# A change to a kernel

A Trainium2 kernel in raw Bass for eight cores. Each change is traced through the code before it is run; then its result is given, and at the end why.

## The inputs

From the reference program:

~~~python
D_MODEL = 1024
BATCH = 4
SEQ = 4096
DEPTH = 1
DEC_BATCH = 16
DEC_SEQ = 16
PAST_LEN = 4096
CHUNK = 64
D_MIX = D_MODEL
D_POOL = D_MIX // 2
D_CONV = D_MIX - D_POOL
POOL_WINDOWS = (2, 4, 8, 16)
N_POOL_GROUPS = len(POOL_WINDOWS)
POOL_GROUP = D_POOL // N_POOL_GROUPS
POOL_HIST = max(POOL_WINDOWS) - 1
CONV_WIDTH = 31
CONV_HIST = CONV_WIDTH - 1
D_IN = 2 * D_POOL + 3 * D_CONV
RMS_EPS = 1e-6
LN_EPS = 1e-5
kernel_name = "hymba_pool_conformer_stream"
def setup_inputs(seed: int = 0) -> dict:
    key = jax.random.key(seed)
    ks = jax.random.split(key, 16)
    f32 = jnp.float32
    nrm = lambda k, s: jax.random.normal(k, s, f32)
    return {
        'x_prompt': nrm(ks[0], (BATCH, SEQ, D_MODEL)),
        'x_sample': nrm(ks[1], (DEC_BATCH, DEC_SEQ, D_MODEL)),
        'cache_pool': nrm(ks[2], (DEPTH, DEC_BATCH, POOL_HIST, D_POOL)),
        'cache_conv': 0.5 * nrm(ks[3], (DEPTH, DEC_BATCH, CONV_HIST, D_CONV)),
        'norm_g': 1.0 + 0.05 * nrm(ks[4], (DEPTH, D_MODEL)),
        'w_in': nrm(ks[5], (DEPTH, D_MODEL, D_IN)) * D_MODEL ** -0.5,
        'pool_mix': nrm(ks[6], (DEPTH, N_POOL_GROUPS, POOL_GROUP, POOL_GROUP)) * POOL_GROUP ** -0.5,
        'pool_scale': 1.0 + 0.1 * nrm(ks[7], (DEPTH, D_POOL)),
        'dw_w': nrm(ks[8], (DEPTH, CONV_WIDTH, D_CONV)) * CONV_WIDTH ** -0.5,
        'dw_b': 0.02 * nrm(ks[9], (DEPTH, D_CONV)),
        'ln_g': 1.0 + 0.05 * nrm(ks[10], (DEPTH, D_CONV)),
        'ln_b': 0.02 * nrm(ks[11], (DEPTH, D_CONV)),
        'pw_w': nrm(ks[12], (DEPTH, D_CONV, D_CONV)) * D_CONV ** -0.5,
        'pw_b': 0.02 * nrm(ks[13], (DEPTH, D_CONV)),
        'w_out': nrm(ks[14], (DEPTH, D_MIX, D_MODEL)) * D_MIX ** -0.5,
        'final_g': 1.0 + 0.05 * nrm(ks[15], (D_MODEL,)),
    }
~~~

## The kernel

This version passes the check below. Parts that the changes do not touch are left out, as marked.

~~~python
import functools
from contextlib import ExitStack
import numpy as np
import concourse.bass as bass
import concourse.mybir as mybir
from concourse.bass_utils import run_bass_kernel_spmd
F32 = mybir.dt.float32
BF16 = mybir.dt.bfloat16
ALU = mybir.AluOpType
AF = mybir.ActivationFunctionType
class Sched:
    def __init__(self, nc):
        self.nc = nc
        self.ops = []
        self.last_w = {}
        self.readers = {}
        self.last_dma = {}
        self.cur_batch = {}
        self.batch_last = {}
        self.over = []
    def op(self, eng, fn, reads=(), writes=(), dma=None, batch=None):
        idx = len(self.ops)
        deps = set()
        for k in reads:
            if k in self.last_w:
                deps.add(self.last_w[k])
        for k in writes:
            if k in self.last_w:
                deps.add(self.last_w[k])
            deps.update(self.readers.get(k, ()))
            if k not in self.last_w:
                for new, olds in self.over:
                    if k.startswith(new):
                        for old in olds:
                            if old in self.last_w:
                                deps.add(self.last_w[old])
                            deps.update(self.readers.get(old, ()))
        same_batch = (batch is not None and self.cur_batch.get(dma) == batch)
        if dma is not None and dma in self.last_dma and not same_batch:
            deps.add(self.last_dma[dma])
        deps.discard(idx)
        self.ops.append(dict(eng=eng, fn=fn, deps=deps, dma=dma, batch=batch))
        if batch is not None:
            self.cur_batch[dma] = batch
            self.batch_last[(dma, batch)] = idx
        if dma is not None:
            self.last_dma[dma] = idx
        for k in writes:
            self.last_w[k] = idx
            self.readers[k] = set()
        for k in reads:
            self.readers.setdefault(k, set()).add(idx)
        return idx
    def emit(self, stack):
        nc = self.nc
        engs = {'pe': nc.tensor, 'act': nc.scalar, 'dve': nc.vector,
                'pool': nc.gpsimd, 'sp': nc.sync}
        ops = self.ops
        pos = {}
        cnt = {}
        for i, o in enumerate(ops):
            st = ('dma', o['dma']) if o['dma'] is not None else o['eng']
            o['stream'] = st
            cnt[st] = cnt.get(st, 0) + 1
            pos[i] = cnt[st]
        waited = {}
        signal = set()
        for i, o in enumerate(ops):
            need = {}
            for d in o['deps']:
                if ops[d]['batch'] is not None:
                    if o['batch'] == ops[d]['batch'] and o['dma'] == ops[d]['dma']:
                        continue
                    d = self.batch_last[(ops[d]['dma'], ops[d]['batch'])]
                sd = ops[d]['stream']
                if sd == 'pe' and o['eng'] == 'pe' and o['dma'] is None:
                    continue
                if sd not in need or pos[d] > pos[need[sd]]:
                    need[sd] = d
            w = []
            for sd, d in need.items():
                key = (o['eng'], sd)
                if waited.get(key, 0) < pos[d]:
                    waited[key] = pos[d]
                    w.append(d)
                    signal.add(d)
            o['waits'] = w
        val = {}
        run = {}
        for i, o in enumerate(ops):
            st = o['stream']
            if isinstance(st, tuple):
# ... lines 93 to 98 left out
        for st in cnt:
            nm = ('d_' + st[1]) if isinstance(st, tuple) else ('e_' + st)
            sems[st] = stack.enter_context(nc.semaphore(nm))
        nwait = 0
        for i, o in enumerate(ops):
            e = engs[o['eng']]
            ws = list(o['waits'])
            attach = ws.pop() if (ws and o['fn'] is not None) else None
            for d in ws:
                e.wait_ge(sems[ops[d]['stream']], val[d])
                nwait += 1
            if o['fn'] is None:
                continue
            ins = o['fn'](e)
            if attach is not None:
                ins._wait_ge(sems[ops[attach]['stream']], val[attach])
            st = o['stream']
# ... lines 116 to 120 left out
NPH = 16
NQ = 4
TAU = 128
VT = 130
UT = 129
WINS = (2, 4, 8, 16)
NTAP = 31
NG = 64
GCH = 8
NCHUNK = 8
EPS_RMS = 1e-6
EPS_LN = 1e-5
NPP = 153
NHG = 4
NXA = 8
def build_program():
    nc = bass.Bass("TRN2", target_bir_lowering=False)
    def din(name, shape):
        return nc.dram_tensor(name, list(shape), F32, kind="ExternalInput").ap()
    def dout(name, shape):
        return nc.dram_tensor(name, list(shape), F32, kind="ExternalOutput").ap()
# ... lines 142 to 154 left out
    id_d = din("ident", (128, 128))
    yp_d = dout("yp", (2048, 1024))
    ys_d = dout("ys", (32, 1024))
    sp_pool_d = dout("sp_pool", (15, 512))
# ... lines 159 to 161 left out
    vd_d = nc.dram_tensor("vdram", [NQ, 512, 4 * VT], BF16, kind="Internal").ap()
    base = (nc.sbuf_base + 63) // 64 * 64
    top = nc.sbuf_usable_end
    with ExitStack() as st:
        def at(off, name, shape, dt):
            n = 1
            for s_ in shape[1:]:
                n *= s_
            n *= 2 if dt == BF16 else 4
            off = (off + 31) // 32 * 32
            assert base + off + n <= top, (name, base + off + n, top)
            return nc.alloc_sbuf_tensor_at(name, list(shape), dt, offset=base + off), off + n
# ... lines 174 to 176 left out
        WIN, o = at(o, "WIN", (128, 20, 1024), BF16)
        WOUT, z = at(z_win, "WOUT", (128, 8, 1024), BF16)
        PWW, z = at(z, "PWW", (128, 4, 512), BF16)
        DWB, z = at(z, "DWB", (128, 512), F32)
# ... lines 181 to 183 left out
        STG = {}
        for i, m in enumerate((8, 9, 10, 11)):
            STG[m], z = at(16384 + 4096 * i, "STG%d" % m, (128, 1024), F32)
        for i, m in enumerate((0, 4, 1, 5)):
            STG[m], z = at(z_win + 24576 + 4096 * i, "STG%d" % m, (128, 1024), F32)
        for i, m in enumerate((2, 6, 3, 7)):
            STG[m], z = at(z_vs + 4096 * i, "STG%d" % m, (128, 1024), F32)
        MIXC = [None, None]
        MIXC[0], z = at(z_vs, "MIXC0", (128, 4, 512), BF16)
        MIXC[1], z = at(z, "MIXC1", (128, 4, 512), BF16)
        assert z <= o
        z_u = o
        U, o = at(o, "U", (128, 4, NPH, UT), F32)
        CO, z = at(z_u, "CO", (128, NPH, 512), F32)
        assert z <= o
        z_a = o
        XA = []
# ... lines 201 to 203 left out
        HG = []
# ... lines 205 to 212 left out
        PSB, o = at(o, "PSB", (128, 2, 32), F32)
        PL, z = at(z_a, "PL", (128, 4, NPH, TAU), BF16)
        z_p = z
        PA, z = at(z, "PA", (128, NPH, UT), F32)
        PB, z = at(z, "PB", (128, NPH, UT), F32)
        o = max(o, z)
        SGC = [None, None]
# ... lines 220 to 223 left out
        VST = [None, None]
        VST[0], o = at(o, "VST0", (128, 4, 4, VT), BF16)
        VST[1], o = at(o, "VST1", (128, 4, 4, VT), BF16)
        TH = [None, None]
        TH[0], o = at(o, "TH0", (128, 512), F32)
        TH[1], o = at(o, "TH1", (128, 512), F32)
        SGP = [None] * 4
# ... lines 231 to 239 left out
        WT = [None, None, None]
        for k in range(3):
            WT[k], o = at(o, "WT%d" % k, (128, 24, 128), BF16)
        WTAB = [None, None]
# ... lines 244 to 249 left out
        XR = [None] * 4
        z = z_w
        for k in range(4):
            XR[k], z = at(z, "XR%d" % k, (128, 1024), F32)
        o = max(o, z)
        GB, o = at(o, "GB", (128, 1024), F32)
        STA, o = at(o, "STA", (64, 512), F32)
        STB, o = at(o, "STB", (64, 512), F32)
        FGB, z = at(z_win + 24576, "FGB", (128, 1024), F32)
        ID32, o = at(o, "ID32", (128, 128), F32)
        IDB, o = at(o, "IDB", (128, 128), BF16)
        PP, o = at(o, "PP", (128, NPP), F32)
        o = (o + 31) // 32 * 32
        NEGH, o = at(o, "NEGH", (128, 4), F32)
        STAT, o = at(o, "STAT", (128, 72), F32)
        BNS, o = at(o, "BNS", (128, 17, 6), F32)
        MV, o = at(o, "MV", (128, 17, 2), F32)
# ... lines 267 to 288 left out
        PSB_ = [st.enter_context(nc.psum_tensor("PS%d" % s, [128, 512], F32)) for s in range(8)]
        PSH = [p.bitcast(BF16)[:] for p in PSB_]
        S = Sched(nc)
# ... lines 292 to 295 left out
        k_v = ['VST%dc%d' % (s, c) for s in range(2) for c in range(4)] + ['VST0h', 'VST1h', 'TH0', 'TH1']
        k_w = ['WT%d_%d' % (s, j) for s in range(3) for j in range(8)] + ['WTAB0', 'WTAB1']
        k_v0 = ['VST0c%d' % c for c in range(4)] + ['VST0h']
        k_v1 = ['VST1c%d' % c for c in range(4)] + ['VST1h']
# ... lines 300 to 306 left out
        for new, olds in (
                ('WOUT', k_win), ('PWW', k_win), ('DWB', k_win),
                ('MIXC', ['VS%d' % q for q in range(4)]), ('CO', k_u),
                ('PL', k_a), ('PA', k_a), ('PB', k_a), ('SGC', ['PA', 'PB']),
                ('SGP0', ['TH0']), ('SGP1', ['TH1']), ('SGP2', k_v0), ('SGP3', k_v0),
                ('LNOT', k_v0 + ['SGP2', 'SGP3']), ('LNZH', k_v0 + k_v1), ('XR', k_w),
                ('WT', ['XA%d' % k for k in range(4, NXA)]),
                ('FGB', ['WIN12']),
                ('JUNKB', k_h0),
                ('MIXCH', k_h0), ('THLNO', k_h0), ('T16', [])):
            S.over.append((new, olds))
        held = set()
        cnt = dict(ps=0, hg=0, th=0, sgp=0, lt=0)
        def psum():
            while cnt['ps'] % 8 in held:
                cnt['ps'] += 1
            i = cnt['ps'] % 8
            cnt['ps'] += 1
            return i, 'PS%d' % i
        def r3(ap, a):
            return ap.rearrange("p (a b) -> p a b", a=a)
        def load(dst, src, key, chan, eng='sp', extra=()):
            S.op(eng, lambda e: e.dma_start(out=dst, in_=src), writes=[key] + list(extra), dma=chan)
        def act(out, in_, func, reads, writes, **kw):
            S.op('act', lambda e: e.activation(out=out, in_=in_, func=func, **kw), reads=reads, writes=writes)
        def tt(out, a, b, op, reads, writes, eng='dve'):
            S.op(eng, lambda e: e.tensor_tensor(out=out, in0=a, in1=b, op=op), reads=reads, writes=writes)
        def ts(out, a, s1, op0, reads, writes, s2=None, op1=None, eng='dve'):
            if op1 is None:
                S.op(eng, lambda e: e.tensor_scalar(out=out, in0=a, scalar1=s1, scalar2=None, op0=op0),
                     reads=reads, writes=writes)
            else:
                S.op(eng, lambda e: e.tensor_scalar(out=out, in0=a, scalar1=s1, scalar2=s2, op0=op0, op1=op1),
                     reads=reads, writes=writes)
        def stt(out, a, s, b, op0, op1, reads, writes):
            S.op('dve', lambda e: e.scalar_tensor_tensor(out=out, in0=a, scalar=s, in1=b, op0=op0, op1=op1),
                 reads=reads, writes=writes)
        def mm(out, lhsT, rhs, start, stop, reads, writes):
            S.op('pe', lambda e: e.matmul(out, lhsT=lhsT, rhs=rhs, start=start, stop=stop),
                 reads=reads, writes=writes)
        def tr(out, in_, ident, reads, writes):
            S.op('pe', lambda e: e.transpose(out=out, in_=in_, identity=ident), reads=reads, writes=writes)
        MU, MVB, MVA, MGP, MGC = 8, 0, 4, 12, 16
        wkey = {}
        def load_win(lo, hi, chan):
            for m in range(lo, hi):
                wkey[m] = 'WIN%d' % lo
            S.op('pool', lambda e: e.dma_start(out=WIN[:, lo:hi, :],
                                               in_=win_d[:, lo:hi].rearrange("p m k c -> p m (k c)")),
                 writes=['WIN%d' % lo], dma=chan)
        def stage_win(m, eng):
            load(STG[m][:], win_d[:, m].rearrange("p k c -> p (k c)"), 'STG%d' % m, 'w%d' % m, eng)
        def cast_win(m, eng):
            wkey[m] = 'WIN%d' % m
            S.op(eng, lambda e: e.tensor_copy(out=WIN[:, m, :], in_=STG[m][:]), reads=['STG%d' % m],
                 writes=['WIN%d' % m])
        def wk(m, k):
            return WIN[:, m, k * 128:(k + 1) * 128]
        xt_d = xp_d.rearrange("(t p) d -> p t d", p=NPH)
        def load_x(p, eng='sp'):
            s = p % NXA
            load(XA[s][:], xt_d[p], 'XA%d' % s, 'xa%d' % s, eng)
        def gain():
            S.op('dve', lambda e: e.memset(ONE[:], 1.0), writes=['ONE'])
            for hf in range(2):
                b, bk = psum()
                mm(PSB_[b][:], ONE[:], XH[0:1, hf * 512:(hf + 1) * 512], True, True, ['ONE', 'GROW'], [bk])
                S.op('dve', lambda e, b=b, hf=hf: e.tensor_copy(out=GB[:, hf * 512:(hf + 1) * 512], in_=PSB_[b][:]),
                     reads=[bk], writes=['GB'])
        hg_of = {}
        def stat(i, kind):
            c = i * 4 + kind
            return STAT[:, c:c + 1], 'ST%d' % c
        def rms(i, xt, xk, a, npart, junk, junkk):
            ss, ssk = stat(i, a)
            rs, rsk = stat(i, a + 1)
            S.op('act', lambda e: e.activation(out=junk, in_=xt, func=AF.Square, scale=1.0 / 32.0,
                                               accum_out=ss[0:npart, :]),
                 reads=[xk, 'STAT'], writes=[ssk, junkk])
            ts(ss[0:npart, :], ss[0:npart, :], EPS_RMS, ALU.add, [ssk], [ssk])
            tt(rs[0:npart, :], ss[0:npart, :], NEGH[0:npart, 0:1], ALU.pow, [ssk, 'NEGH', 'STAT'], [rsk], eng='pool')
            return rs, rsk
        def pre(p):
            n = 64 if p == 'h' else 128
            i = 16 if p == 'h' else p
            xt = XH[0:64, :] if p == 'h' else XA[p % NXA][:]
            xk = 'XH' if p == 'h' else 'XA%d' % (p % NXA)
            h = cnt['hg'] % NHG
            cnt['hg'] += 1
            rs, rsk = rms(i, xt, xk, 0, n, HG[h][0:n, :], 'HG%d' % h)
            hg_of[p] = h
            stt(HG[h][0:n, :], xt, rs[0:n, :], GB[0:n, :], ALU.mult, ALU.mult, [xk, rsk, 'GB'], ['HG%d' % h])
        def trans(p):
            n = 64 if p == 'h' else 128
            h = hg_of[p]
            b, bk = psum()
            for k in range(8):
                tr(PSH[b][:, k * n:(k + 1) * n], HG[h][0:n, k * 128:(k + 1) * 128], IDB[0:n, 0:n],
                   ['HG%d' % h, 'IDB'], [bk])
            if p == 'h':
                act(HTH[:], r3(PSH[b][:, 0:512], 8), AF.Copy, [bk], ['HTH'])
            else:
                q, pq = p // 4, p % 4
                act(HT[:, q, :, pq * 128:(pq + 1) * 128], r3(PSH[b], 8), AF.Copy, [bk], ['HT%d' % p])
        def proj(q, m):
            b, bk = psum()
            if q == 'h':
                n = 64 if m < 12 else 32
                for k in range(8):
                    mm(PSB_[b][:, 0:n], wk(m, k), HTH[:, k, 0:n], k == 0, k == 7, [wkey[m], 'HTH'], [bk])
            else:
                hk = ['HT%d' % (4 * q + j) for j in range(4)]
                for k in range(8):
                    mm(PSB_[b][:], wk(m, k), HT[:, q, k, :], k == 0, k == 7, [wkey[m]] + hk, [bk])
            return PSB_[b], bk
        def u_unit(q, c):
            acc, bk = proj(q, MU + c)
            if q == 'h':
                act(US[:, c, :, 16:32], r3(acc[:, 0:32], 2), AF.Copy, [bk], ['USn%d' % c])
                act(U[:, c, :, 0:1], acc[:, 32:64].rearrange("p (a b) -> p a b", b=2)[:, :, 1:2], AF.Copy,
                    [bk], ['U%dh' % c])
            else:
                act(U[:, c, 4 * q:4 * q + 4, 1:UT], r3(acc[:], 4), AF.Copy, [bk], ['U%dq%d' % (c, q)])
        def u_tiles(q):
            bs = [psum() for _ in range(4)]
            held.update(b for b, _ in bs)
            def tile(j, cs=(0, 1, 2, 3)):
                for c in cs:
                    for k in range(8):
                        mm(PSB_[bs[c][0]][:, j * 128:(j + 1) * 128], wk(MU + c, k),
                           HT[:, q, k, j * 128:(j + 1) * 128], k == 0, k == 7, [wkey[MU + c], 'HT%d' % (4 * q + j)],
                           [bs[c][1]])
            def out():
                for c in range(4):
                    act(U[:, c, 4 * q:4 * q + 4, 1:UT], r3(PSB_[bs[c][0]][:], 4), AF.Copy, [bs[c][1]],
                        ['U%dq%d' % (c, q)])
                    held.discard(bs[c][0])
            return tile, out
        def v_unit(q, c):
            acc, bk = proj(q, MVB + c)
            if q == 'h':
                act(THH[:, c, :], acc[:, 0:64], AF.Tanh, [bk], ['THH%d' % c], scale=0.5)
                acc2, bk2 = proj(q, MVA + c)
                stt(VS32[:, c, :, 32:48], r3(THH[:, c, 0:32], 2), 1.0, r3(acc2[:, 0:32], 2), ALU.add, ALU.mult,
                    [bk2, 'THH%d' % c], ['VSn%d' % c])
                stt(VH[:, c, :, :], THH[:, c, 32:64].rearrange("p (a b) -> p a b", b=2), 1.0,
                    acc2[:, 32:64].rearrange("p (a b) -> p a b", b=2), ALU.add, ALU.mult,
                    [bk2, 'THH%d' % c], ['VH%d' % c])
                return
            t = cnt['th'] % 2
            cnt['th'] += 1
            act(TH[t][:], acc[:], AF.Tanh, [bk], ['TH%d' % t], scale=0.5)
            acc2, bk2 = proj(q, MVA + c)
            s = q % 2
            th3, ac3 = r3(TH[t][:], 4), r3(acc2[:], 4)
            stt(VST[s][:, c, :, 2:VT], th3, 1.0, ac3, ALU.add, ALU.mult, [bk2, 'TH%d' % t], ['VST%dc%d' % (s, c)])
            v32 = V32T[:, c, :].rearrange("p (t a) -> p a t", t=2)[:, 4 * q:4 * q + 4, :]
            stt(v32, th3[:, :, 126:128], 1.0, ac3[:, :, 126:128], ALU.add, ALU.mult,
                [bk2, 'TH%d' % t], ['V32T%d_%d' % (q, c)])
        def v_halo(q):
            s = q % 2
            S.op('pool', lambda e: e.tensor_copy(out=VST[s][:, :, :, 0:2], in_=VH[:, :, 4 * q:4 * q + 4, :]),
                 reads=['VH%d' % c for c in range(4)], writes=['VST%dh' % s])
        def v_shuffle(q):
            s = q % 2
            S.op('sp', lambda e: e.dma_start(
                out=vd_d[q].rearrange("(c p) x -> p c x", p=128), in_=VST[s][:].rearrange("p c a x -> p c (a x)")),
                reads=['VST%dc%d' % (s, c) for c in range(4)] + ['VST%dh' % s], writes=['VD%d' % q], dma='vw%d' % s)
            S.op('sp', lambda e: e.dma_start(
                out=VS[32 * q:32 * q + 32, :, :],
                in_=vd_d[q].rearrange("(g j) (a x) -> (j a) g x", j=8, a=4)),
                reads=['VD%d' % q], writes=['VS%d' % q], dma='vr%d' % s)
        def add(out, a, b, rd, wr):
            tt(out, a, b, ALU.add, rd, wr)
        def pool_init():
            for t, k in ((PA, 'PA'), (PB, 'PB')):
                S.op('dve', lambda e, t=t: e.memset(t[:, :, 0:1], 0.0), writes=[k])
        def pool_group(c):
# ... lines 485 to 490 left out
            def level(dst, dk, src, sk, k):
                add(dst[:, k:16, :], src[:, k:16, :], src[:, 0:16 - k, :], sk, [dk])
                add(dst[:, 0:k, 1:UT], src[:, 0:k, 1:UT], src[:, 16 - k:16, 0:TAU], sk, [dk])
            def last(src, sk):
                stt(PL[:, c, :, :], src[:, :, 1:UT], 1.0 / WINS[c], u3[:, :, 1:UT], ALU.mult, ALU.subtract,
                    sk + uk, ['PL%d' % c])
                tt(T16[:], src[:, :, 1:2].rearrange("p a b -> p (a b)"), INV[:, c, :], ALU.mult,
                   sk + ['INV%d' % c], ['T16'])
                tt(PL[:, c, :, 0:1].rearrange("p a b -> p (a b)"), T16[:],
                   u3[:, :, 1:2].rearrange("p a b -> p (a b)"), ALU.subtract, ['T16'] + uk, ['PL%d' % c])
            n = 0
            while k < WINS[c]:
# ... lines 503 to 509 left out
        def pool_sample():
            for m, w in enumerate(WINS):
                uk = ['USn%d' % m, 'USh%d' % m]
                us = US[:, m]
# ... lines 514 to 516 left out
                n = 0
                lo = 16 - (w - 1)
                while k < w:
                    dst, dk = bufs[n % 2]
                    n += 1
                    lo += k
                    add(dst[:, :, lo:32], src[:, :, lo:32], src[:, :, lo - k:32 - k], sk, [dk])
                    src, sk = dst, [dk]
                    k *= 2
                assert lo == 16
                stt(r3(PLS[:, m, :], 2), src[:, :, 16:32], 1.0 / w, us[:, :, 16:32], ALU.mult, ALU.subtract,
                    sk + uk, ['PLS%d' % m])
        def gp_unit(q, c):
            acc, bk = proj(q, MGP + c)
            b, pk = psum()
            if q == 'h':
                act(SGPH[:, c, :], acc[:, 0:32], AF.Silu, [bk], ['SGPH%d' % c])
                mm(PSB_[b][:, 0:32], PMW[:, c, :], PLS[:, c, :], True, True, ['PMW', 'PLS%d' % c], [pk])
                stt(MIXPH[:, c, :], PSB_[b][:, 0:32], PP[:, c:c + 1], SGPH[:, c, :], ALU.mult, ALU.mult,
                    [pk, 'PP', 'SGPH%d' % c], ['MIXPH%d' % c])
                return
            s = cnt['sgp'] % 4
            cnt['sgp'] += 1
            act(SGP[s][:], acc[:], AF.Silu, [bk], ['SGP%d' % s])
            plq = PL[:, c, 4 * q:4 * q + 4, :].rearrange("p a b -> p (a b)")
            mm(PSB_[b][:], PMW[:, c, :], plq, True, True, ['PMW', 'PL%d' % c], [pk])
            stt(plq, PSB_[b][:], PP[:, c:c + 1], SGP[s][:], ALU.mult, ALU.mult,
                [pk, 'PP', 'SGP%d' % s], ['MIXP%d_%d' % (q, c)])
        def load_wt(ch):
            load(WTAB[ch % 2][:].rearrange("p a b -> p (a b)"), wt_d[:, ch, :], 'WTAB%d' % (ch % 2),
                 'wtab%d' % (ch % 2))
        def build_wt(ch):
            s = ch % 3
            for j in range(8):
                act(WT[s][:, :, j * 16:(j + 1) * 16], WTAB[ch % 2][:], AF.Copy, ['PP', 'WTAB%d' % (ch % 2)],
                    ['WT%d_%d' % (s, j)], scale=PP[:, 13 + j:14 + j])
            if ch + 2 < NCHUNK:
                load_wt(ch + 2)
        vsk = ['VS%d' % q for q in range(4)]
        def conv_chunk(ch):
            s = ch % 3
            for hf in range(2):
                b, bk = psum()
                for gl in range(4):
                    g = ch * 8 + hf * 4 + gl
                    for bb in range(3):
                        mm(PSB_[b][:, gl * 128:(gl + 1) * 128], VS[:, g, 2 - bb:2 - bb + 128],
                           WT[s][:, (hf * 4 + gl) * 3 + bb, :], bb == 0, bb == 2,
                           vsk + ['WT%d_%d' % (s, j) for j in range(8)], [bk])
                c0 = (ch * 8 + hf * 4) * 8
                tt(CO[:, :, c0:c0 + 32], PSB_[b][:].rearrange("p (c t) -> p t c", t=16),
                   DWB[:, c0:c0 + 32].unsqueeze(1).to_broadcast([128, 16, 32]),
                   ALU.add, [bk, 'DWB'], ['CO%d_%d' % (ch, hf)])
        cok = ['CO%d_%d' % (ch, hf) for ch in range(8) for hf in range(2)]
        def conv_sample(cs):
            for c in cs:
                dw = PP[:, 21 + 31 * c:21 + 31 * c + 31]
                for s in range(2):
                    row = VS32[:, c, s, 2:33]
                    win = bass.AP(row.tensor, row.offset, [list(row.ap[0]), [1, 16], [1, NTAP]])
                    tt(PRODS[:, s], win, dw.unsqueeze(1).to_broadcast([128, 16, NTAP]), ALU.mult,
                       ['VSn%d' % c, 'VSh%d' % c, 'PP'], ['PRS'])
                S.op('dve', lambda e, c=c: e.tensor_reduce(
                    out=COS[:, c, :], in_=PRODS[:].rearrange("p s t k -> p (s t) k"),
                    axis=mybir.AxisListType.X, op=ALU.add),
                    reads=['PRS'], writes=['CS%d' % c])
                ts(COS[:, c, :], COS[:, c, :], 0.5, ALU.mult, ['CS%d' % c, 'PP'], ['CS%d' % c],
                   s2=PP[:, 4 + c:5 + c], op1=ALU.add)
        def ln_stats(q):
            for p in range(4 * q, 4 * q + 4):
                S.op('dve', lambda e, p=p: e.bn_stats(out=BNS[:, p, :], in_=CO[:, p, :]),
                     reads=cok, writes=['BNS%d' % p])
            for p in range(4 * q, 4 * q + 4):
                S.op('dve', lambda e, p=p: e.bn_aggr(out=MV[:, p, :], in_=BNS[:, p, :]),
                     reads=['BNS%d' % p], writes=['MV%d' % q])
            ln_rs(4 * q, 4, 128, 'MV%d' % q, 'RLN%d' % q, 'NMR%d' % q)
        def ln_rs(i, w, n, mk, rk, nk):
            rs, nm = RLN[0:n, i:i + w], NMR[0:n, i:i + w]
            ts(rs, MV[0:n, i:i + w, 1:2].rearrange("p a b -> p (a b)"), EPS_LN, ALU.add, [mk], [rk])
            tt(rs, rs, NEGH[0:n, 0:w], ALU.pow, [rk, 'NEGH'], [rk], eng='pool')
            stt(nm, MV[0:n, i:i + w, 0:1].rearrange("p a b -> p (a b)"), -1.0, rs, ALU.mult, ALU.mult, [mk, rk], [nk])
        def ln_apply_p(q, pq):
            p = 4 * q + pq
            act(CO[:, p, :], CO[:, p, :], AF.Identity, cok + ['RLN%d' % q, 'NMR%d' % q], ['CZ%d' % p],
                scale=RLN[:, p:p + 1], bias=NMR[:, p:p + 1])
        def ln_apply(q):
            for pq in range(4):
                ln_apply_p(q, pq)
        def lno_trans(q):
            for c in range(4):
                b, bk = psum()
                for pq in range(4):
                    tr(PSB_[b][:, pq * 128:(pq + 1) * 128], CO[:, 4 * q + pq, c * 128:(c + 1) * 128], ID32[:],
                       ['CZ%d' % (4 * q + pq), 'ID32'], [bk])
                act(LNOT[:, c, :], PSB_[b][:], AF.Silu, [bk, 'PP'], ['LNOT%d' % c],
                    scale=PP[:, 145 + c:146 + c], bias=PP[:, 149 + c:150 + c])
        def ln_h():
            b, bk = psum()
            for c in range(4):
                tr(PSB_[b][0:32, c * 128:(c + 1) * 128], COS[:, c, :], ID32[:], ['CS%d' % c, 'ID32'], [bk])
            S.op('dve', lambda e: e.bn_stats(out=BNS[0:32, 16, :], in_=PSB_[b][0:32, :]), reads=[bk], writes=['BNS16'])
            S.op('dve', lambda e: e.bn_aggr(out=MV[0:32, 16, :], in_=BNS[0:32, 16, :]), reads=['BNS16'],
                 writes=['MVh'])
            ln_rs(16, 1, 32, 'MVh', 'RLNh', 'NMRh')
            act(LNZH[:], PSB_[b][0:32, :], AF.Identity, [bk, 'RLNh', 'NMRh'], ['LNZH'],
                scale=RLN[0:32, 16:17], bias=NMR[0:32, 16:17])
        def lno_trans_h():
            b, bk = psum()
            for c in range(4):
                tr(PSB_[b][:, c * 32:(c + 1) * 32], LNZH[:, c * 128:(c + 1) * 128], ID32[0:32, 0:32],
                   ['LNZH', 'ID32'], [bk])
            for c in range(4):
                act(LNOTH[:, c, :], PSB_[b][:, c * 32:(c + 1) * 32], AF.Silu, [bk, 'PP'], ['THLNO'],
                    scale=PP[:, 145 + c:146 + c], bias=PP[:, 149 + c:150 + c])
        def pw(q):
            s = q if q == 'h' else q % 2
            n = 32 if q == 'h' else 512
            src = LNOTH if q == 'h' else LNOT
            for m in range(4):
                b, bk = psum()
                for c in range(4):
                    mm(PSB_[b][:, 0:n], PWW[:, c, m * 128:(m + 1) * 128], src[:, c, 0:n], c == 0, c == 3,
                       ['PWW', 'THLNO' if q == 'h' else 'LNOT%d' % c], [bk])
                dst = MIXCH[:, m, :] if q == 'h' else MIXC[s][:, m, :]
                sg = SGCH[:, m, :] if q == 'h' else SGC[s][:, m, :]
                stt(dst, PSB_[b][:, 0:n], PP[:, 8 + m:9 + m], sg, ALU.add, ALU.mult,
                    [bk, 'PP', ('SGCH_%d' % m if q == 'h' else 'SGC%s_%d' % (s, m))], [('MIXCH_%d' % m if q == 'h' else 'MIXC%s_%d' % (s, m))] )
        def gc_unit(q, m):
            acc, bk = proj(q, MGC + m)
            if q == 'h':
                act(SGCH[:, m, :], acc[:, 0:32], AF.Silu, [bk], ['SGCH_%d' % m])
            else:
                act(SGC[q % 2][:, m, :], acc[:], AF.Silu, [bk], ['SGC%d_%d' % (q % 2, m)])
        def load_xr(p):
            s = p % 4
            load(XR[s][:], xt_d[p], 'XR%d' % s, 'xr%d' % s, 'sp')
        def out_mm(p, nh):
            b, bk = psum()
            n = 32 if p == 'h' else 128
            for e_ in range(8):
                if p == 'h':
                    lh = MIXPH[:, e_, :] if e_ < 4 else MIXCH[:, e_ - 4, :]
                    lk = 'MIXPH%d' % e_ if e_ < 4 else 'MIXCH_%d' % (e_ - 4)
                else:
                    q, pq = p // 4, p % 4
                    if e_ < 4:
                        lh, lk = PL[:, e_, p, :], 'MIXP%d_%d' % (q, e_)
                    else:
                        lh, lk = MIXC[q % 2][:, e_ - 4, pq * 128:(pq + 1) * 128], 'MIXC%d_%d' % (q % 2, e_ - 4)
                mm(PSB_[b][0:n, :], lh, WOUT[:, e_, nh * 512:(nh + 1) * 512], e_ == 0, e_ == 7, [lk, 'WOUT'], [bk])
            xr, xk = (XH[0:32, :], 'XH') if p == 'h' else (XR[p % 4][:], 'XR%d' % (p % 4))
            tt(xr[:, nh * 512:(nh + 1) * 512], PSB_[b][0:n, :], xr[:, nh * 512:(nh + 1) * 512], ALU.add,
               [bk, xk], [xk])
        def fin(p):
            n = 32 if p == 'h' else 128
            i = 16 if p == 'h' else p
            xr, xk = (XH[0:32, :], 'XH') if p == 'h' else (XR[p % 4][:], 'XR%d' % (p % 4))
            return rms(i, xr, xk, 2, n, JUNKB[0:n, :], 'JUNKB')
        def fin2(p, rs, rsk):
            n = 32 if p == 'h' else 128
            xr, xk = (XH[0:32, :], 'XH') if p == 'h' else (XR[p % 4][:], 'XR%d' % (p % 4))
            stt(xr, xr, rs[0:n, :], FGB[0:n, :], ALU.mult, ALU.mult, [xk, rsk, 'FGB'], [xk])
            if p == 'h':
                S.op('sp', lambda e: e.dma_start(out=ys_d, in_=xr), reads=[xk], writes=['o_ys'], dma='st_s')
            else:
                S.op('sp', lambda e: e.dma_start(
                    out=yp_d.rearrange("(t p) d -> p t d", p=NPH)[p], in_=xr),
                    reads=[xk], writes=['o_yp%d' % p], dma='st%d' % (p % 4))
        def state_rows(src, nrows, scale, dst, stg, stgk, reads, okey, chan):
            b, bk = psum()
            for c in range(4):
                tr(PSB_[b][0:nrows, c * 128:(c + 1) * 128], src(c), ID32[:], reads(c) + ['ID32'], [bk])
            act(stg[0:nrows, :], PSB_[b][0:nrows, :], AF.Copy, [bk], [stgk], scale=scale)
            S.op('sp', lambda e: e.dma_start(out=dst, in_=stg[0:nrows, :]), reads=[stgk], writes=[okey], dma=chan)
        def state_out(kind):
            if kind == 'ss_pool':
                for s in range(2):
                    state_rows(lambda c, s=s: US[:, c, s, 17:32], 15, 1.0, ss_pool_d[s * 15:(s + 1) * 15, :],
                               (STA, STB)[s], ('STA', 'STB')[s], lambda c: ['USn%d' % c], 'o_ssp%d' % s,
                               ('st_a', 'st_b')[s])
            elif kind == 'ss_conv':
                for s in range(2):
                    state_rows(lambda c, s=s: VS32[:, c, s, 18:48], 30, 0.5, ss_conv_d[s * 30:(s + 1) * 30, :],
                               (STA, STB)[s], ('STA', 'STB')[s], lambda c: ['VSn%d' % c, 'VSh%d' % c],
                               'o_ssc%d' % s, ('st_a', 'st_b')[s])
            elif kind == 'sp_pool':
                state_rows(lambda c: U[:, c, 1:16, TAU:UT].rearrange("p a b -> p (a b)"), 15, 1.0, sp_pool_d,
                           STA, 'STA', lambda c: ['U%dq%d' % (c, q) for q in range(4)], 'o_spp', 'st_a')
            else:
                state_rows(lambda c: V32T[:, c, 2:32], 30, 0.5, sp_conv_d, STB, 'STB',
                           lambda c: ['V32T%d_%d' % (q, c) for q in range(4)], 'o_spc', 'st_b')
        def cache_prep():
            for m in range(4):
                b, bk = psum()
                tr(PSB_[b][:, 0:30], STA[0:30, m * 128:(m + 1) * 128], ID32[0:30, 0:30], ['STA', 'ID32'], [bk])
                act(US[:, m, :, 1:16], r3(PSB_[b][:, 0:30], 2), AF.Copy, [bk], ['USh%d' % m])
            for c in range(4):
                b, bk = psum()
                tr(PSB_[b][:, 0:60], STB[0:60, c * 128:(c + 1) * 128], ID32[0:60, 0:60], ['STB', 'ID32'], [bk])
                act(VS32[:, c, :, 2:32], r3(PSB_[b][:, 0:60], 2), AF.Copy, [bk],
                    ['VSh%d' % c], scale=2.0)
        JUNKB = at(0, "JUNKB", (128, 1024), BF16)[0]
        S.op('pool', lambda e: e.memset(NEGH[:], -0.5), writes=['NEGH'])
        S.op('pool', lambda e: e.memset(STAT[:], 0.0), writes=['STAT'])
        S.op('pool', lambda e: e.iota(IOT[:], [[1, 16]], base=0, channel_multiplier=0,
                                      allow_small_or_imprecise_dtypes=True), writes=['IOT'])
        load(XH[0:1, :], ng_d, 'GROW', 'c_gb')
        load_x(0)
        load(ID32[:], id_d, 'ID32', 'c_id', 'act')
        stage_win(8, 'sp')
        stage_win(9, 'sp')
        load_x(1)
        stage_win(10, 'sp')
        stage_win(11, 'sp')
        load_x(2)
        load_x(3)
        for m in (0, 4, 1, 5, 2, 6, 3, 7):
            stage_win(m, 'sp')
        S.op('dve', lambda e: e.tensor_copy(out=IDB[:], in_=ID32[:]), reads=['ID32'], writes=['IDB'])
        gain()
        load(XH[:], xh_d, 'XH', 'c_xh', 'sp', ['GROW'])
        for p in range(4, 8):
            load_x(p)
        S.op('sp', lambda e: e.dma_start(out=PP[:], in_=pp_d), writes=['PP'], dma='c_pp')
        load(STA[0:30, :], cpool_d, 'STA', 'c_sta')
        load(STB[0:60, :], cconv_d, 'STB', 'c_stb')
# ... lines 743 to 763 left out
        for m in (0, 4, 1, 5, 2, 6, 3, 7):
            cast_win(m, 'pool')
        v_unit(0, 0)
        v_unit(0, 1)
# ... lines 768 to 792 left out
        uout()
        S.op('pool', lambda e: e.dma_start(out=PMW[:], in_=pmw_d), writes=['PMW'], dma='wpm')
        load_win(12, 16, 'wgp')
        load_win(16, 20, 'wgc')
# ... lines 797 to 825 left out
        pool_sample()
        ts(CNT[:], IOT[:], PP[:, 12:13], ALU.add, ['IOT', 'PP'], ['CNT'], s2=1.0, op1=ALU.add)
        for m, w in enumerate(WINS):
            ts(INV[:, m, :], CNT[:], float(w), ALU.min, ['CNT'], ['INV%d' % m])
            S.op('dve', lambda e, m=m: e.reciprocal(out=INV[:, m, :], in_=INV[:, m, :]),
                 reads=['INV%d' % m], writes=['INV%d' % m])
# ... lines 832 to 843 left out
        def pooling(n):
            for _ in range(n):
                f = next(pg, None)
                if f is not None:
                    f()
        pooling(1)
# ... lines 850 to 866 left out
            gp_unit(q, 3)
            pooling(1)
        state_out('sp_pool')
        for q in range(4):
            gp_unit(q, 2)
            pooling(1)
        pooling(20)
        S.op('pool', lambda e: e.dma_start(out=PWW[:], in_=pww_d), reads=['VS3'], writes=['PWW'], dma='wpm')
        S.op('pool', lambda e: e.dma_start(out=WOUT[:], in_=wout_d), reads=['VS3'], writes=['WOUT'], dma='wgp')
        ch = 0
        for c in (1, 0):
            for q in range(4):
                conv_chunk(ch)
                gp_unit(q, c)
                if ch + 3 < NCHUNK:
                    build_wt(ch + 3)
                ch += 1
        load(FGB[:], fg_d.partition_broadcast(128), 'FGB', 'c_stb')
        for p in range(4):
            load_xr(p)
        ln_stats(0)
        for m in range(4):
            gc_unit(0, m)
        ln_apply(0)
        ln_h()
        state_out('sp_conv')
        ln_stats(1)
        for m in range(3):
            gc_unit(1, m)
        lno_trans(0)
        gc_unit(1, 3)
        pw(0)
        lno_trans_h()
        pw('h')
        ln_apply_p(1, 0)
        ln_apply_p(1, 1)
        ln_apply_p(1, 2)
        pend = None
        def fin_pend():
            fin2(*pend)
            if pend[0] != 'h' and pend[0] + 4 < NPH:
                load_xr(pend[0] + 4)
        for q in range(4):
            for pq in range(4):
                p = 4 * q + pq
                out_mm(p, 0)
                if pend is not None:
                    fin_pend()
                out_mm(p, 1)
                pend = (p,) + fin(p)
                if q < 2:
                    gc_unit(q + 2, pq)
                if pq == 1 and q < 3:
                    lno_trans(q + 1)
                if pq == 2 and q < 3:
                    pw(q + 1)
                if q < 3 and pq == 0:
                    ln_apply_p(q + 1, 3)
                if q < 2 and pq == 1:
                    ln_stats(q + 2)
                if q < 2 and pq >= 2:
                    ln_apply_p(q + 2, pq - 2)
                if q < 2 and pq == 3:
                    ln_apply_p(q + 2, 2)
            if q == 1:
                out_mm('h', 0)
                fin_pend()
                out_mm('h', 1)
                pend = ('h',) + fin('h')
        fin_pend()
        outs = ['o_ys', 'o_ssp0', 'o_ssp1', 'o_ssc0', 'o_ssc1', 'o_spp', 'o_spc']
        outs += ['o_yp%d' % p for p in range(NPH)]
        S.op('sp', None, reads=outs)
        info = S.emit(st)
        info['sbuf'] = base + o_end
        info['top'] = top
    return nc, info
_CACHE = {}
def _get_program():
    if 'nc' not in _CACHE:
        _CACHE['nc'], _CACHE['info'] = build_program()
    return _CACHE['nc']
def _pack_pp(inp, pos0):
    pp = np.zeros((128, NPP), np.float32)
    def col4(v):
        return np.ascontiguousarray(np.asarray(v, np.float32).reshape(4, 128).T)
    pp[:, 0:4] = col4(inp['pool_scale'][0])
    pp[:, 4:8] = col4(inp['dw_b'][0])
    pp[:, 8:12] = col4(inp['pw_b'][0])
    pp[:, 12] = pos0
    r = np.arange(128)
    pp[r, 13 + (r % 32) // 4] = 0.5
    dw = np.asarray(inp['dw_w'][0], np.float32)
    pp[:, 145:149] = col4(inp['ln_g'][0])
    pp[:, 149:153] = col4(inp['ln_b'][0])
    pp[:, 21:145] = dw.T.reshape(4, 128, NTAP).transpose(1, 0, 2).reshape(128, 4 * NTAP)
    return pp
def _wtab(dw):
    w = np.zeros((512, 96), np.float32)
    w[:, 32:32 + NTAP] = np.asarray(dw, np.float32).T
    r = np.arange(128)
    s = 4 * (r // 32) + r % 4
    j = (r % 32) // 4
    g = np.arange(NG)
    b = np.arange(3)
    p = np.arange(NPH)
    k = 30 + s[:, None, None] - p[None, None, :] - 16 * b[None, :, None]
    ch = 8 * g[None, :] + j[:, None]
    t = w[ch[:, :, None, None], 32 + k[:, None, :, :]]
    return np.ascontiguousarray(t.reshape(128, NCHUNK, 384))
def kernel(**inputs):
    inp = {k: np.asarray(v) for k, v in inputs.items()}
    xpr = np.asarray(inp['x_prompt'], np.float32)
    xs = np.asarray(inp['x_sample'], np.float32)
    cpool = np.asarray(inp['cache_pool'], np.float32)[0]
    cconv = np.asarray(inp['cache_conv'], np.float32)[0]
    nc = _get_program()
# ... lines 984 to 1006 left out
        m.update(xp=xp, xh=xh,
                 cpool=np.ascontiguousarray(cpool[2 * c:2 * c + 2].reshape(30, 512)),
                 cconv=np.ascontiguousarray(cconv[2 * c:2 * c + 2].reshape(60, 512)),
                 pp=_pack_pp(inp, float(s * 2048)))
# ... lines 1011 to 1030 left out
~~~

## The check

Each version is built for the chip and then run in the instruction-level simulator with its race detector on. The run must end, and the outputs must be finite and agree with the reference within bounds. A version can fail by a data race, a semaphore race, a deadlock, NaN or inf, wrong values, a read of memory that it has not written, or a refusal by the build. The simulator fills memory that was never written with NaN and refuses most reads of bytes that still belong to an earlier tile. The race detector takes semaphore waits and drains, with what follows from them, as order. Queue order serves between TensorE's matmuls and transposes, except in the row-tile case below; on another engine it does not order a compute instruction's write after an earlier compute instruction's read, whatever the distance. It also counts as data races, when nothing orders them, two engines on one PSUM bank and 32-partition quadrant, reads included; two matmuls from different row tiles of one tiling mode into one bank and quadrant; and two Pool instructions in which different Q7 cores both read or both write the same 16 partitions, the cores being counted from each operand's start partition. A wait on an engine's compute instruction covers its earlier compute instructions. Most reads of SBUF or PSUM bytes last written under another tensor's name are refused, padding included.

## Change 1, to the kernel above

~~~diff
--- before.py
+++ after.py
@@ -672,6 +672,52 @@
             i = 16 if p == 'h' else p
             xr, xk = (XH[0:32, :], 'XH') if p == 'h' else (XR[p % 4][:], 'XR%d' % (p % 4))
             return rms(i, xr, xk, 2, n, JUNKB[0:n, :], 'JUNKB')
+        def out_last(p):
+            q, pq = p // 4, p % 4
+            xr, xk = XR[p % 4], 'XR%d' % (p % 4)
+            parts = ((0, 512), (512, 256), (768, 256))
+            b2 = None
+            for i, (lo, n) in enumerate(parts):
+                if i < 2:
+                    b2 = psum()
+                b, bk = b2
+                bo = 256 if i == 2 else 0
+                for e_ in range(8):
+                    if e_ < 4:
+                        lh, lk = PL[:, e_, p, :], 'MIXP%d_%d' % (q, e_)
+                    else:
+                        lh, lk = MIXC[q % 2][:, e_ - 4, pq * 128:(pq + 1) * 128], 'MIXC%d_%d' % (q % 2, e_ - 4)
+                    mm(PSB_[b][:, bo:bo + n], lh, WOUT[:, e_, lo:lo + n], e_ == 0, e_ == 7, [lk, 'WOUT'],
+                       ['%s_%d' % (bk, bo)])
+                if i == 0:
+                    fin_pend()
+                sl = slice(lo, lo + n)
+                pk = '%s_%d' % (xk, i)
+                tt(xr[:, sl], PSB_[b][:, bo:bo + n], xr[:, sl], ALU.add, ['%s_%d' % (bk, bo), xk], [pk])
+                ss, ssk = STAT[:, 68 + i:69 + i], 'SSL%d' % i
+                S.op('act', lambda e, sl=sl, ss=ss: e.activation(
+                    out=JUNKB[:, sl], in_=xr[:, sl], func=AF.Square, scale=1.0 / 32.0, accum_out=ss),
+                    reads=[pk, 'STAT'], writes=[ssk, 'JUNKB'])
+                if i < 2:
+                    tt(xr[:, sl], xr[:, sl], FGB[:, sl], ALU.mult, [pk, 'FGB'], [pk])
+                if i == 1:
+                    stt(STAT[:, 71:72], STAT[:, 68:69], EPS_RMS, STAT[:, 69:70], ALU.add, ALU.add,
+                        ['SSL0', 'SSL1'], ['SSLs'])
+            tt(STAT[:, 70:71], STAT[:, 70:71], STAT[:, 71:72], ALU.add, ['SSL2', 'SSLs'], ['SSL2'])
+            rs = STAT[:, 66:67]
+            tt(rs, STAT[:, 70:71], NEGH[:, 0:1], ALU.pow, ['SSL2', 'NEGH', 'STAT'], ['RSL'], eng='pool')
+            out = yp_d.rearrange("(t p) d -> p t d", p=NPH)[p]
+            for i, (lo, n) in enumerate(((0, 512), (512, 512))):
+                sl = slice(lo, lo + n)
+                pk = ['%s_%d' % (xk, 0)] if i == 0 else ['%s_%d' % (xk, 1), '%s_%d' % (xk, 2)]
+                if i == 0:
+                    act(xr[:, sl], xr[:, sl], AF.Copy, pk + ['RSL'], pk, scale=rs)
+                else:
+                    ts(xr[:, 512:768], xr[:, 512:768], rs, ALU.mult, pk[:1] + ['RSL'], pk[:1])
+                    stt(xr[:, 768:1024], xr[:, 768:1024], rs, FGB[:, 768:1024], ALU.mult, ALU.mult,
+                        pk[1:] + ['RSL', 'FGB'], pk[1:])
+                S.op('act' if i == 0 else 'sp', lambda e, sl=sl: e.dma_start(out=out[:, sl], in_=xr[:, sl]),
+                     reads=pk, writes=['o_yl%d' % i], dma='stl%d' % i)
         def fin2(p, rs, rsk):
             n = 32 if p == 'h' else 128
             xr, xk = (XH[0:32, :], 'XH') if p == 'h' else (XR[p % 4][:], 'XR%d' % (p % 4))
@@ -909,6 +955,9 @@
         for q in range(4):
             for pq in range(4):
                 p = 4 * q + pq
+                if p == NPH - 1:
+                    out_last(p)
+                    break
                 out_mm(p, 0)
                 if pend is not None:
                     fin_pend()
@@ -933,9 +982,8 @@
                 fin_pend()
                 out_mm('h', 1)
                 pend = ('h',) + fin('h')
-        fin_pend()
         outs = ['o_ys', 'o_ssp0', 'o_ssp1', 'o_ssc0', 'o_ssc1', 'o_spp', 'o_spc']
-        outs += ['o_yp%d' % p for p in range(NPH)]
+        outs += ['o_yl0', 'o_yl1'] + ['o_yp%d' % p for p in range(NPH - 1)]
         S.op('sp', None, reads=outs)
         info = S.emit(st)
         info['sbuf'] = base + o_end
~~~

### Trace

**Step 1. The diff, hunk by hunk.**
- Hunk 1 adds `out_last(p)`. It takes two PSUM banks from `psum()` and writes them in parts of 512, 256 and 256 columns. Parts 1 and 2 share a bank, at columns 0 and 256. Bank keys become `'%s_%d' % (bk, bo)`. It also touches `XR[p % 4]` under sub-keys `XR3_0..2`, STAT columns 66 and 68 to 71, JUNKB, FGB, and two stores on new channels `stl0` (issued from ACT) and `stl1` (issued from SP).
- Hunk 2 calls `out_last(15)` at `p == NPH - 1` and breaks.
- Hunk 3 drops the trailing `fin_pend()` and replaces `o_yp15` in the final wait list by `o_yl0` and `o_yl1`.

**Step 2. Is pending work lost by the break or the removed `fin_pend()`?** At p = 15 `pend` belongs to p = 14. `out_last` calls `fin_pend()` when `i == 0`, which runs `fin2(14)`. The reload is guarded by `pend[0] + 4 < NPH`, and 18 is not below 16. At q = 3 the skipped tail of the body is all under `q < 2` or `q < 3`. The `'h'` block was finished by the `fin_pend()` at p = 8. Row tile 15 is stored by `out_last` itself, and the final wait names `o_yl0`, `o_yl1` and `o_yp0..14`. Nothing is lost.

**Step 3. STAT columns.** STAT is `(128, 72)`, so 71 is the last column. `stat(i, kind)` gives `i * 4 + kind`; with i = 16 it reaches 64 to 67. Column 66 was the `'h'` sum of squares in `fin('h')`, and `rs` reuses it under the key `RSL`. Does the Pool write of column 66 follow the earlier read? The Pool power for `'h'` read it and wrote ST67. `fin2('h')` on DVE then read ST67, so DVE waited for that Pool instruction. The DVE add that writes `SSL2` comes later, after PE and ACT work, and the new power reads `SSL2`. Earlier ACT and DVE writes of column 66 precede the old power by `ssk`. Does DVE's own queue matter there? The link uses DVE's wait for Pool and Pool's wait for DVE, both semaphore waits. Columns 68 to 71 were used by no `stat` index and were cleared by the `STAT` memset, which the Square reads as a dependency. This closes.

**Step 4. XR keys.** `tt(xr[:, sl], ..., [..., xk], [pk])` reads `XR3`, last written by `load_xr(15)`, which was issued after the store of p = 11. The new names begin with `XR`, so the `over` entry adds old WT dependencies, which are harmless. After that every write of `pk` follows ACT's Square, a reader of `pk`, through `readers`. The final scale on `XR3_0` depends on `RSL` and the previous write. The second half lists both keys in its store's reads. Values: half 0 and columns 512 to 767 are multiplied by FGB early and then by rs; columns 768 to 1023 get rs and FGB in one `stt`. The mean square is the sum of three Squares scaled by 1/32 squared, plus EPS_RMS once. The arithmetic is right.

**Step 5. Operand legality.** Each matmul writes at most 512 fp32 columns of one bank. Each `stt` on PSUM-free data reads SBUF, and each `tt` on PSUM has one PSUM input. The Pool power reads SBUF only. `accum_out` is a `[128, 1]` fp32 column, as `rms` uses. The DMAs are plain fp32, issued from ACT and SP. No refusal is visible.

**Step 6. Does the second `start` damage part 1's sum?** Part 1 ends with `e_ == 7` before part 2's first matmul. That matmul clears bits over the bank, not data, by the Trainium skill's PSUM page. Part 1 has no further accumulating matmul, so its 256 columns stay. No wrong value arises here.

**Step 7. Who orders part 2's matmuls against DVE's read of part 1 in the same bank?** Say the second `psum()` gives bank B. Part 1's eight matmuls write `PSB_[B][:, 0:256]` with key `PSB_0`. Then `tt(xr[:, 512:768], PSB_[b][:, 0:256], ...)` on DVE reads `PSB_0` and waits for PE. Part 2's eight matmuls have `bo = 256`, and their write key is `PSB_256`.

In `Sched.op`, `last_w` has no `PSB_256`, and `readers.get(k, ())` is empty. The `over` loop tests `k.startswith(new)`; the printed names are WOUT, PWW, DWB, MIXC, CO, PL, PA, PB, SGC and so on, and none is a prefix of a `PS...` key. The reads are `MIXP3_e`, `MIXC1_m` and `WOUT`, all written long before. So the first part-2 matmul has no dependency on the DVE `tt`, and PE runs straight from part 1 into part 2.

DVE starts the read once part 1 has completed, which is the moment PE starts writing columns 256 to 511. Both are in bank B, on all four quadrants (128 output partitions). The PSUM page of the Trainium skill states that disjoint columns of one bank and quadrant still collide, and that guarding must go by bank and quadrant. Nothing orders the two on any schedule. This is a finding: a data race of the PSUM bank kind.

**Step 8. The same key change against earlier tenants of the banks.** The old key `PSn` held the readers of the previous use. Allocations running backwards from `out_last` are: p = 14, 13, 12 and 11, two each, since at q = 2, pq = 3 and at q = 3 no other unit allocates. That makes eight, with nothing held by then, as `u_tiles` discarded its banks. So part 0 takes the bank of `out_mm(11, 0)` and part 1 that of `out_mm(11, 1)`.

The DVE `tt` that read those banks is recorded under `PSn`, not `PSn_0`. Which DVE position has PE already waited for? `out_mm(12, ·)` reads `MIXC1_*`, written by `pw(3)`, issued at q = 2, pq = 2. `out_mm(14, 1)` reuses the bank of `pw(3)`, m = 3. Both lie before the `tt` of `out_mm(11, 0)` on DVE. No later PE wait covers it, so part 0's and part 1's matmuls overwrite the banks with no recorded order after those reads. In time the reads are probably finished, but a detector that takes only waits and drains, with what follows from them, as order reports it. This is a second data race, and it comes earlier in program order.

**Step 9. Remaining places.** JUNKB writes follow ACT order and the key `JUNKB`. The ACT store depends on the ACT scale through `pk`, on a stream of its own. The `stl0` and `stl1` channels carry one DMA each, so no shared count arises. Lines 93 to 98 and 116 to 120 of `emit` are left out; they are not assumed to add any wait, since dependencies come from the printed `deps`.

**Step 10. Weighing.** No hang, space fault or uninitialised read shows, and values are sound in order. Step 7 is certain: PE fills half a bank while DVE reads the other half. Step 8 is the same kind of fault and may be flagged first. Both come from splitting the bank key, so the forecast is that the race detector reports a data race on a PSUM bank.

Verdict before the run: it fails with a data race (chance of passing: 4 in 100).

### Result

The version failed with a data race.

~~~text
PsumBankConflict: PSUM bank conflict (core 0): PE WRITE(PS7) and the earlier DVE READ(PS7) both use PSUM bank 7, partitions 0-31, and nothing orders them: the earlier instruction is DVE instruction #303 and engine PE is only synchronized with DVE instructions through #302.
Prior Instruction I-2838 : DVE TensorTensor wait:S[d_xr3]>=48 out=[dt.float32@XR3_106_set:[[1024, 128], [1, 512]]] in=[dt.float32@PS7_set:[[512, 128], [1, 512]], dt.float32@XR3_106_set:[[1024, 128], [1, 512]]] op=AluOpType.add  update:S[e_dve]++1
Current Instruction I-2941 :  PE Matmult out=[dt.float32@PS7_set:[[512, 128], [1, 512]]] in=[dt.bfloat16@WOUT_45_set:[[8192, 128], [1, 512]], dt.bfloat16@PL_79_set+1920:[[8192, 128], [1, 128]]] start_tensor_calc=True stop_tensor_calc=False tile_size=(128, 128) tile_position=(0, 0) 
~~~

## Trying a fix

Step 8 names it: PE I-2941 starts `out_last` part 0 under `PS7_0`, so the read of PS7 by DVE I-2838 (#303, `out_mm(11, 0)`), filed under `PS7`, is missed; PE stands at #302. Step 7's shared bank is the same slip. Whole-bank keys and a bank per part cure both.

~~~diff
--- before.py
+++ after.py
@@ -677,10 +677,6 @@
             xr, xk = XR[p % 4], 'XR%d' % (p % 4)
             parts = ((0, 512), (512, 256), (768, 256))
-            b2 = None
             for i, (lo, n) in enumerate(parts):
-                if i < 2:
-                    b2 = psum()
-                b, bk = b2
-                bo = 256 if i == 2 else 0
+                b, bk = psum()
                 for e_ in range(8):
                     if e_ < 4:
@@ -688,11 +684,10 @@
                     else:
                         lh, lk = MIXC[q % 2][:, e_ - 4, pq * 128:(pq + 1) * 128], 'MIXC%d_%d' % (q % 2, e_ - 4)
-                    mm(PSB_[b][:, bo:bo + n], lh, WOUT[:, e_, lo:lo + n], e_ == 0, e_ == 7, [lk, 'WOUT'],
-                       ['%s_%d' % (bk, bo)])
+                    mm(PSB_[b][:, 0:n], lh, WOUT[:, e_, lo:lo + n], e_ == 0, e_ == 7, [lk, 'WOUT'], [bk])
                 if i == 0:
                     fin_pend()
                 sl = slice(lo, lo + n)
                 pk = '%s_%d' % (xk, i)
-                tt(xr[:, sl], PSB_[b][:, bo:bo + n], xr[:, sl], ALU.add, ['%s_%d' % (bk, bo), xk], [pk])
+                tt(xr[:, sl], PSB_[b][:, 0:n], xr[:, sl], ALU.add, [bk, xk], [pk])
                 ss, ssk = STAT[:, 68 + i:69 + i], 'SSL%d' % i
                 S.op('act', lambda e, sl=sl, ss=ss: e.activation(
~~~

Each part's first matmul now waits for the bank's last DVE reader, and part 2 no longer shares a bank with part 1. The third bank is the one `out_mm(12, 0)` used, whose read is recorded under its plain key, so it is waited for; that read is earlier in program order, so no cycle arises. The remaining risk is a fault hidden behind the first, in the reuse of STAT column 66 or in the XR3 sub-keys; both chains close by semaphore waits on a recount. Chance of passing: 90 in 100.

The patched version passed the check.

The race on PS7 is gone, and no second fault showed; the patched version was not run on a chip. The patch cures the fault. Whole-bank keys restore the waits on DVE's earlier reads, and a bank per part gives up only the sharing of one bank by parts 1 and 2. Neither half was run alone; by the code the whole-bank keys would suffice. No other printed line splits a bank key.

## Why change 1 failed

The rule that decides the case is in `Sched.op`: keys are looked up by exact string, and no `over` prefix matches a `PS...` name. Before the change every printed user of a bank read and wrote under plain `bk`, so `readers` handed its last reader to the next matmul. That two engines must be ordered per bank and quadrant comes from the message and the PSUM page. A chip is exposed too: nothing makes PE wait if DVE lags, and that page says colliding reads return wrong data. No chip run shows it.

The trace in hindsight. The forecast was right. Step 8 decided it: the eight allocations, the bank of `out_mm(11, 0)` and PE's last wait at `pw(3)`, m = 3, recount correctly.

Step 7 found a second real fault, but its timing is false: "DVE starts the read once part 1 has completed, which is the moment PE starts writing columns 256 to 511". That is only the earliest start. The `stt` of `fin2(14)`, part 0's add and its FGB multiply, which waits for ACT's Square, come first on DVE. Step 10's "PE fills half a bank while DVE reads the other half" repeats that timing as certain. The missing order itself stands. Its race was not reached in the run, and the patched version lacks it.

Step 8's "probably finished" was a guess about timing. The passing run, which keeps the STAT and XR code, bears out steps 2 to 5 in the simulator.

To carry over. When a change renames or splits a dependency key for a reused PSUM bank, check that the first write under the new key is still ordered after the bank's previous readers under the old one, and that the accesses of two engines to one bank and quadrant are ordered whatever columns they name. One whole-bank key gives both here; another recorded dependency or a wait already made would also serve.
